# A change to a kernel

A Trainium2 kernel in Tile. Each change is traced through the code before it is run; then its result is given, and at the end why.

## The inputs

From the reference program:

~~~python
D_MODEL = 2048
BATCH = 1
SEQ = 512
DEPTH = 1
PLE_DIM = 256
CHUNK = 128
SGU_GROUPS = 8
SGU_GROUP_DIM = 128
SGU_WIDTH = SGU_GROUPS * SGU_GROUP_DIM
SB_HEADS = 8
SB_HEAD_DIM = 128
SB_WIDTH = SB_HEADS * SB_HEAD_DIM
Q_BLOCK = 128
FFN_HIDDEN = ((8 * D_MODEL + 3 * 256 - 1) // (3 * 256)) * 256
EPS = 1e-6
IN_COLS = 2 * SGU_WIDTH + 3 * SB_WIDTH + 2 * D_MODEL
kernel_name = "hybrid_sgu_stickbreaking_block"
_drawn_inputs = setup_inputs
def setup_inputs(seed: int = 0) -> dict:
    key = jax.random.key(seed)
    ks = jax.random.split(key, 20)
    f = jnp.float32
    def nrm(k, shape, fan_in):
        return jax.random.normal(k, shape, f) * (fan_in ** -0.5)
    def gain(k, shape):
        return 1.0 + 0.05 * jax.random.normal(k, shape, f)
    return {
        "x": jax.random.normal(ks[0], (BATCH, SEQ, D_MODEL), f),
        "p": jax.random.normal(ks[1], (DEPTH, BATCH, SEQ, PLE_DIM), f),
        "attn_norm_g": gain(ks[2], (DEPTH, D_MODEL)),
        "w_in": nrm(ks[3], (DEPTH, D_MODEL, IN_COLS), D_MODEL),
        "sgu_norm_g": gain(ks[4], (DEPTH, SGU_GROUPS, SGU_GROUP_DIM)),
        "w_s": nrm(ks[5], (DEPTH, SGU_GROUPS, CHUNK, CHUNK), CHUNK),
        "b_s": 1.0 + 0.1 * jax.random.normal(ks[6], (DEPTH, SGU_GROUPS, CHUNK), f),
        "q_norm_g": gain(ks[7], (DEPTH, SB_HEAD_DIM)),
        "k_norm_g": gain(ks[8], (DEPTH, SB_HEAD_DIM)),
        "w_up_a": nrm(ks[9], (DEPTH, SGU_WIDTH, D_MODEL), SGU_WIDTH),
        "w_up_b": nrm(ks[10], (DEPTH, SB_WIDTH, D_MODEL), SB_WIDTH),
        "w_o": nrm(ks[11], (DEPTH, D_MODEL, D_MODEL), D_MODEL),
        "ffn_norm_g": gain(ks[12], (DEPTH, D_MODEL)),
        "w_ffn_in": nrm(ks[13], (DEPTH, D_MODEL, 2 * FFN_HIDDEN), D_MODEL),
        "w_ffn_out": nrm(ks[14], (DEPTH, FFN_HIDDEN, D_MODEL), FFN_HIDDEN),
        "ple_norm_g": gain(ks[15], (DEPTH, D_MODEL)),
        "w_ple_gate": nrm(ks[16], (DEPTH, D_MODEL, D_MODEL), D_MODEL),
        "w_ple": nrm(ks[17], (DEPTH, PLE_DIM, D_MODEL), PLE_DIM),
    }
def setup_inputs(seed=0):
    import zlib
    import numpy as np
    out = dict(_drawn_inputs(seed))
    spreads = {}
    factors = {'sgu_norm_g': 5.143, 'q_norm_g': 7.316, 'k_norm_g': 7.445, 'ple_norm_g': 22.925}
    for name, (base, spread) in spreads.items():
        noise = np.random.default_rng([zlib.crc32(name.encode()), seed]).standard_normal(out[name].shape)
        drawn = base * np.exp(spread * noise) if base else spread * noise
        out[name] = __import__('jax').numpy.asarray(drawn.astype(out[name].dtype))
    for name, factor in factors.items():
        out[name] = (out[name] * factor).astype(out[name].dtype)
    return out
~~~

## The kernel

This version passes the check below.

~~~python
import heapq
from contextlib import ExitStack, contextmanager
import numpy as np
import concourse.bass as bass
import concourse.tile as tile
from concourse import mybir
from concourse.masks import make_identity
from concourse._compat import with_exitstack
F32 = mybir.dt.float32
F32R = mybir.dt.float32r
AF = mybir.ActivationFunctionType
ALU = mybir.AluOpType
AX = mybir.AxisListType
PSUM = bass.MemoryType.PSUM
P = 128
T = 512
NT = T // P
D = 2048
KU = D // (2 * P)
HID = 5632
KH = HID // P
HEADS = 8
GROUPS = 8
PLE = 256
EPS = 1e-6
CH = 6
M1, M2, M3, M4, M5, M6, M7 = (1, 1), (2, 5), (5, 3), (6, 4), (0, 6), (4, 0), (3, 2)
@with_exitstack
def hybrid_layer(
    ctx: ExitStack,
    tc: tile.TileContext,
    xT: bass.AP,
    pT: bass.AP,
    gains: bass.AP,
    w_in: bass.AP,
    wsT: bass.AP,
    b_s: bass.AP,
    w_up_a: bass.AP,
    w_up_b: bass.AP,
    w_o: bass.AP,
    w_ffn_in: bass.AP,
    w_ffn_out: bass.AP,
    w_gate: bass.AP,
    w_ple: bass.AP,
    outT: bass.AP,
):
    nc = tc.nc
    consts = ctx.enter_context(tc.tile_pool(name="consts", bufs=1))
    wp = ctx.enter_context(tc.tile_pool(name="wp", bufs=3))
    keep = ctx.enter_context(tc.tile_pool(name="keep", bufs=1))
    tmp = ctx.enter_context(tc.tile_pool(name="tmp", bufs=2))
    psm = ctx.enter_context(tc.tile_pool(name="psm", bufs=2, space=PSUM))
    psa = ctx.enter_context(tc.tile_pool(name="psa", bufs=1, space=PSUM))
    names = iter(range(1 << 30))
    def nm(s):
        return f"{s}_{next(names)}"
    def wide():
        return wider()[:, :1024]
    def wider():
        return tmp.tile([P, 1280], F32, tag="out", name=nm("out"))
    def small_bank():
        return psa.tile([P, T], F32, tag="small", name=nm("small"))
    banks = iter(range(1 << 30))
    count = iter(range(1 << 30))
    psr = psa.tile([P, T], F32, name="psr")
    def bank():
        tag = ("psy", "psp", "psq")[next(banks) % 3]
        return psm.tile([P, T], F32, tag=tag, name=nm(tag))
    clock = [0]
    waiting = []
    newest = {}
    def mark(instruction):
        newest[instruction.ins.engine] = instruction.ins.name
    def after(n, fn):
        heapq.heappush(waiting, (clock[0] + n, next(names), fn))
    def traced():
        return nc.cur_bb.bb.instructions
    def tick():
        clock[0] += 1
        if not (waiting and waiting[0][0] <= clock[0]):
            return
        last = traced()[-1]
        while waiting and waiting[0][0] <= clock[0]:
            heapq.heappop(waiting)[2]()
        for i in reversed(traced()):
            if i is last:
                break
            if i.engine in newest:
                tc.add_manual_dep(
                    i, newest[i.engine],
                    mybir.DependencyInfo(mybir.DependencyClass.NoSync,
                                         mybir.DependencyReason.DATA),
                    reason="in its place among the units")
    def beside(steps, first=1):
        def step():
            n = next(steps, None)
            if n is not None:
                after(n, step)
        after(first, step)
    def finish_waiting():
        while waiting:
            clock[0] = max(clock[0], waiting[0][0])
            heapq.heappop(waiting)[2]()
    def split_into(hi, lo, src):
        return (nc.scalar.activation(hi, src, AF.Copy),
                nc.vector.tensor_tensor(out=lo, in0=src, in1=hi.bitcast(F32), op=ALU.subtract))
    def mm3(ps, sh, sl, mh, ml, start, stop):
        nc.tensor.matmul(ps, sh, mh, start=start, stop=False)
        nc.tensor.matmul(ps, sh, ml, start=False, stop=False)
        return nc.tensor.matmul(ps, sl, mh, start=False, stop=stop)
    def operands(hi, lo, sums, raw, n, dve_sums):
        if dve_sums:
            nc.vector.tensor_tensor(out=sums[:, : dve_sums * n], in0=raw[:, : dve_sums * n],
                                    in1=raw[:, n : (dve_sums + 1) * n], op=ALU.add)
        nc.gpsimd.tensor_tensor(out=sums[:, dve_sums * n : 3 * n],
                                in0=raw[:, dve_sums * n : 3 * n],
                                in1=raw[:, (dve_sums + 1) * n : 4 * n], op=ALU.add)
        last = nc.gpsimd.tensor_tensor(out=sums[:, 3 * n : 5 * n], in0=raw[:, : 2 * n],
                                       in1=raw[:, 2 * n : 4 * n], op=ALU.subtract)
        split_into(hi[:, 5 * n : 7 * n], lo[:, 5 * n : 7 * n], raw[:, n : 3 * n])
        for i in (last, *split_into(hi[:, : 5 * n], lo[:, : 5 * n], sums[:, : 5 * n])):
            mark(i)
    weight_pools = [(wp, i) for i in range(3)]
    def weight_slot():
        pool, i = weight_pools.pop(0)
        weight_pools.append((pool, i))
        return (pool.tile([P, 7 * P], F32R, tag=f"whi{i}", name=nm("whi"), bufs=1),
                pool.tile([P, 7 * P], F32R, tag=f"wlo{i}", name=nm("wlo"), bufs=1),
                pool.tile([P, 5 * P], F32, tag=f"wsum{i}", name=nm("wsum"), bufs=1))
    @contextmanager
    def more_weights(n):
        with tc.tile_pool(name=nm("more"), bufs=1) as pool:
            weight_pools.extend((pool, i) for i in range(n))
            yield
            weight_pools[:] = [w for w in weight_pools if w[0] is not pool]
    def weight_unit(src):
        raw = wp.tile([P, 4 * P], F32, tag="raw", name=nm("raw"), bufs=4)
        nc.sync.dma_start(out=raw, in_=src)
        hi, lo, sums = weight_slot()
        operands(hi, lo, sums, raw, P, 0)
        return hi, lo
    def weight_plain(src, cols):
        raw = wp.tile([P, 4 * P], F32, tag="raw", name=nm("raw"), bufs=4)
        nc.sync.dma_start(out=raw[:, :cols], in_=src)
        hi, lo, _ = weight_slot()
        split_into(hi[:, :cols], lo[:, :cols], raw[:, :cols])
        return hi, lo
    def activation_unit(k, raw):
        hi = keep.tile([P, 7 * 256], F32R, tag=f"fh{k}", name=nm("fh"))
        lo = keep.tile([P, 7 * 256], F32R, tag=f"fl{k}", name=nm("fl"))
        sums = tmp.tile([P, 5 * 256], F32, tag="out", name=nm("xsum"))
        operands(hi, lo, sums, raw, 256, 2)
        return hi, lo
    class Pair:
        def __init__(self, beside=False):
            self.y = psm.tile([P, T], F32, tag="psy", name=nm("psy"))
            self.p = psm.tile([P, T], F32, tag="psp", name=nm("psp"))
            self.q = psm.tile([P, T], F32, tag="psq", name=nm("psq"))
            if beside:
                self.r = small_bank()[:, :256]
            else:
                i = next(count) % 2
                self.r = psr[:, 256 * i : 256 * (i + 1)]
        def add(self, src, unit, start, stop):
            wh, wl = weight_unit(src)
            xh, xl = unit
            for ps, first, last, (w, x) in (
                (self.y[:, :256], 1, 0, M3), (self.y[:, 256:], 0, 1, M1), (self.r, 1, 1, M2),
                (self.p[:, :256], 1, 0, M5), (self.p[:, 256:], 0, 1, M7),
                (self.q[:, :256], 1, 0, M6), (self.q[:, 256:], 0, 1, M4),
            ):
                ws, ms = slice(w * P, (w + 1) * P), slice(x * 256, (x + 1) * 256)
                mark(mm3(ps, wh[:, ws], wl[:, ws], xh[:, ms], xl[:, ms],
                         start and bool(first), stop and bool(last)))
            tick()
        def out(self, o=None):
            t = wider()
            m2 = t[:, 1024:]
            if o is None:
                o = t[:, :1024]
            m00, m01, m10, m11 = (o[:, 256 * i : 256 * (i + 1)] for i in range(4))
            nc.scalar.activation(o[:, :T], self.y, AF.Copy)
            nc.scalar.activation(m11, self.r, AF.Copy)
            nc.scalar.activation(m2, self.r, AF.Copy)
            nc.vector.tensor_tensor(out=m10, in0=m00, in1=self.y[:, 256:], op=ALU.add)
            nc.vector.tensor_tensor(out=o[:, :T], in0=o[:, :T], in1=self.p, op=ALU.add)
            nc.vector.tensor_tensor(out=m01, in0=m01, in1=self.p[:, :256], op=ALU.subtract)
            nc.vector.tensor_tensor(out=o[:, T:], in0=o[:, T:], in1=self.q, op=ALU.subtract)
            nc.vector.tensor_tensor(out=m01, in0=m01, in1=self.q[:, 256:], op=ALU.subtract)
            nc.gpsimd.tensor_tensor(out=m10, in0=m10, in1=m2, op=ALU.subtract)
            return o
    def pairs(srcs, units):
        ps = [Pair(i > 0) for i, _ in enumerate(srcs)]
        n = len(units)
        for k in range(n):
            for p, src in zip(ps, srcs):
                p.add(src[:, k * 4 * P : (k + 1) * 4 * P], units[k](), k == 0, k == n - 1)
        return ps
    def lazy(make):
        made = []
        def get():
            if not made:
                made.append(make())
            return made[0]
        return get
    def phase_pairs(srcs, units):
        todo = list(srcs)
        head, todo = todo[:2], todo[2:]
        for p in pairs(head, units):
            yield p
        for s in todo:
            yield pairs([s], units)[0]
    nc.scalar.preload_act_table_set("natural_log_exp_and_others")
    ng = gains.shape[1]
    res = [keep.tile([P, 1024], F32, tag=f"res{k}", name=nm("res")) for k in range(KU)]
    for k in range(KU):
        nc.sync.dma_start(out=res[k], in_=xT[k])
    gcol = consts.tile([P, ng], F32, name="gcol")
    nc.sync.dma_start(out=gcol, in_=gains)
    g_attn, g_ffn, g_ple, g_sgu, g_q, g_k = 0, 16, 32, 48, 56, 57
    ident = consts.tile([P, P], F32, name="ident")
    make_identity(nc, ident)
    ones = consts.tile([P, P], F32, name="ones")
    nc.vector.memset(ones, 1.0)
    tri = consts.tile([P, P], F32, name="tri")
    nc.gpsimd.affine_select(out=tri, in_=ones, pattern=[[-1, P]], compare_op=ALU.is_gt,
                            fill=0.0, base=0, channel_multiplier=1)
    expo = consts.tile([P, 8], F32, name="expo")
    nc.vector.memset(expo, -0.5)
    def inv_rms(src_ps, n, count):
        ms = tmp.tile([P, 8], F32, tag="ms", name=nm("ms"))[:, :n]
        nc.vector.tensor_scalar(out=ms, in0=src_ps, scalar1=1.0 / count, scalar2=EPS,
                                op0=ALU.mult, op1=ALU.add)
        r = tmp.tile([P, 8], F32, tag="rr", name=nm("rr"), bufs=4)[:, :n]
        nc.gpsimd.tensor_tensor(out=r, in0=ms, in1=expo[:, :n], op=ALU.pow)
        return r
    def spread(cols):
        ps = small_bank()
        for t in range(NT):
            diag = tmp.tile([P, P], F32, tag="diag", name=nm("diag"))
            nc.vector.tensor_scalar(out=diag, in0=ident, scalar1=cols[:, t : t + 1], scalar2=None,
                                    op0=ALU.mult)
            nc.tensor.matmul(ps[:, t * P : (t + 1) * P], ones, diag, start=True, stop=True)
        return ps
    def square_add(res, acc, k):
        sq = wide()
        if k == KU - 1:
            for i in range(2):
                s = slice(i * T, (i + 1) * T)
                nc.scalar.activation(sq[:, s], res[k][:, s], AF.Square)
            return [acc, sq[:, :T], sq[:, T:]]
        nc.scalar.activation(sq, res[k], AF.Square)
        if k == 0:
            nc.vector.tensor_tensor(out=acc, in0=sq[:, :T], in1=sq[:, T:], op=ALU.add)
        else:
            for i in range(2):
                nc.vector.tensor_tensor(out=acc, in0=acc, in1=sq[:, i * T : (i + 1) * T],
                                        op=ALU.add)
    def norm_rows(parts):
        ps = small_bank()
        for t in range(NT):
            for i, q in enumerate(parts):
                nc.tensor.matmul(ps[:, t : t + 1], q[:, t * P : (t + 1) * P], ones[:, 0:1],
                                 start=i == 0, stop=i == len(parts) - 1)
        r = inv_rms(ps[:, :NT], NT, D)
        row = tmp.tile([P, T], F32, tag="row", name=nm("row"), bufs=1)
        nc.scalar.activation(row, spread(r), AF.Copy)
        return row
    def normed(res, k, row, gi, h):
        for i in range(2):
            s = slice(i * T, (i + 1) * T)
            c = gi + 2 * k + i
            nc.vector.scalar_tensor_tensor(out=h[:, s], in0=res[k][:, s], scalar=gcol[:, c : c + 1],
                                           in1=row, op0=ALU.mult, op1=ALU.mult)
        return h
    ple_spill = {}
    def ple_pairs(lo, hi):
        with tc.tile_pool(name="emb", bufs=1) as emb:
            ple_products(emb, lo, hi)
    def ple_products(emb, lo, hi):
        ps_p = []
        for k in range(PLE // P):
            raw = emb.tile([P, T], F32, tag=f"pr{k}", name=nm("pr"))
            nc.sync.dma_start(out=raw, in_=pT[k])
            h = emb.tile([P, T], F32R, tag=f"ph{k}", name=nm("ph"))
            l = emb.tile([P, T], F32R, tag=f"pl{k}", name=nm("pl"))
            split_into(h, l, raw)
            ps_p.append((h, l))
        for j in range(lo, hi):
            wh, wl = weight_plain(w_ple[j], 4 * P)
            o = wide()
            for i in range(2):
                ps = bank()
                for k in range(2):
                    s = slice((2 * i + k) * P, (2 * i + k + 1) * P)
                    mm3(ps, wh[:, s], wl[:, s], *ps_p[k], k == 0, k == 1)
                nc.scalar.activation(o[:, i * T : (i + 1) * T], ps, AF.Copy)
            d = tc.dram_tile([P, 1024], F32, name=nm("ple"))
            nc.sync.dma_start(out=d, in_=o)
            ple_spill[j] = d
    with tc.tile_pool(name="nrm1", bufs=1) as nrm:
        acc = nrm.tile([P, T], F32, tag="acc", name=nm("acc"))
        for k in range(KU):
            parts = square_add(res, acc, k)
        row = norm_rows(parts)
        ple_pairs(0, 4)
    xs = [lazy(lambda k=k, row=row, r=res: activation_unit(k, normed(r, k, row, g_attn, r[k])))
          for k in range(KU)]
    Y_A, Y_B = 0, 4
    gate_spill = {}
    with tc.tile_pool(name="att", bufs=1) as att:
        def a_tile(tag, n=T, bufs=None):
            return att.tile([P, n], F32, tag=tag, name=nm(tag), bufs=bufs)
        def column_rms(o):
            sq = wide()
            nc.scalar.activation(sq, o, AF.Square)
            ps = small_bank()
            for c in range(8):
                nc.tensor.matmul(ps[:, c : c + 1], sq[:, c * P : (c + 1) * P], ones[:, 0:1],
                                 start=True, stop=True)
            return inv_rms(ps[:, :8], 8, P)
        def q_prep(o):
            yield 2
            rq = column_rms(o)
            nc.vector.tensor_scalar(out=rq, in0=rq, scalar1=float(P) ** -0.5, scalar2=None,
                                    op0=ALU.mult)
            for h in range(2):
                yield 3
                s = slice(h * T, (h + 1) * T)
                ps = spread(rq[:, 4 * h : 4 * h + 4])
                nc.vector.scalar_tensor_tensor(out=o[:, s], in0=o[:, s],
                                               scalar=gcol[:, g_q : g_q + 1], in1=ps,
                                               op0=ALU.mult, op1=ALU.mult)
        def k_prep(o, got):
            yield 3
            got.append(column_rms(o))
            nc.vector.tensor_scalar(out=o, in0=o, scalar1=gcol[:, g_k : g_k + 1], scalar2=None,
                                    op0=ALU.mult)
        def flip(o, h):
            ps = small_bank()
            for t in range(NT):
                nc.tensor.transpose(ps[:, t * P : (t + 1) * P],
                                    o[:, h * T + t * P : h * T + (t + 1) * P], ident)
            return ps
        def v_prep(o, v):
            for h in range(2):
                yield 2
                nc.scalar.activation(v[:, h * T : (h + 1) * T], flip(o, h), AF.Copy)
        def attention(rnd, qT, kT, got, v):
            state = {}
            yield 1
            rk = got[0]
            def stage_a(h, j):
                n = (NT - j) * P
                r = rk[:, 4 * h + j : 4 * h + j + 1]
                z = small_bank()[:, :n]
                c = h * T + j * P
                nc.tensor.matmul(z, kT[:, c : c + P], qT[:, c : (h + 1) * T], start=True, stop=True)
                l = a_tile("l")[:, :n]
                nc.scalar.activation(l, z, AF.Abs, scale=r)
                zs = a_tile("zs", bufs=2)[:, :n]
                nc.vector.tensor_scalar(out=zs, in0=z, scalar1=r, scalar2=None, op0=ALU.mult)
                nc.scalar.activation(l, l, AF.Exp, scale=-1.0)
                nc.scalar.activation(l, l, AF.Ln, bias=1.0)
                w = a_tile(f"w{j}", n)
                nc.vector.scalar_tensor_tensor(out=w, in0=zs, scalar=0.0, in1=l,
                                               op0=ALU.min, op1=ALU.subtract)
                nc.vector.scalar_tensor_tensor(out=zs, in0=zs, scalar=0.0, in1=l,
                                               op0=ALU.max, op1=ALU.add)
                nc.gpsimd.affine_select(out=zs[:, :P], in_=zs[:, :P], pattern=[[1, P]],
                                        compare_op=ALU.is_gt, fill=0.0, base=0,
                                        channel_multiplier=-1)
                state[h, j] = zs, w
            def stage_b(h, j):
                n = (NT - j) * P
                sp, w = state.pop((h, j))
                later = state.get((h, "later"))
                tp = small_bank()[:, :n]
                nc.tensor.matmul(tp, tri, sp, start=True, stop=j == NT - 1)
                if j < NT - 1:
                    nc.tensor.matmul(tp[:, P:], ones, later[:, (j + 1) * P :], start=False,
                                     stop=True)
                nc.vector.tensor_tensor(out=w, in0=w, in1=tp, op=ALU.subtract)
                if j == NT - 1:
                    later = a_tile("later")
                    state[h, "later"] = later
                if j > 0:
                    c = (j + 1) * P
                    nc.gpsimd.tensor_copy(later[:, j * P : c], sp[:, :P])
                    if j < NT - 1:
                        nc.vector.tensor_tensor(out=later[:, c:], in0=later[:, c:], in1=sp[:, P:],
                                                op=ALU.add)
                nc.scalar.activation(w, w, AF.Exp)
                nc.gpsimd.affine_select(out=w[:, :P], in_=w[:, :P], pattern=[[1, P]],
                                        compare_op=ALU.is_gt, fill=0.0, base=0,
                                        channel_multiplier=-1)
                state[h, "w", j] = w
            def finish(h):
                y = small_bank()
                for j in range(NT):
                    c = h * T + j * P
                    nc.tensor.matmul(y[:, j * P :], v[:, c : c + P], state.pop((h, "w", j)),
                                     start=j == 0, stop=j == NT - 1)
                nc.scalar.activation(res[Y_B + rnd][:, h * T : (h + 1) * T], y, AF.Copy)
            for h in range(2):
                stage_a(h, 3)
                yield 2
                stage_a(h, 2)
                yield 1
                stage_b(h, 3)
                yield 1
                stage_a(h, 1)
                yield 1
                stage_b(h, 2)
                yield 1
                stage_a(h, 0)
                yield 1
                stage_b(h, 1)
                yield 2
                stage_b(h, 0)
                yield 2
                finish(h)
                yield 1
        def sgu_v(rnd, o):
            for h in range(2):
                g = 2 * rnd + h
                ws = a_tile("w3", P)
                nc.sync.dma_start(out=ws, in_=wsT[g])
                nc.gpsimd.affine_select(out=ws, in_=ws, pattern=[[1, P]], compare_op=ALU.is_ge,
                                        fill=0.0, base=0, channel_multiplier=-1)
                bb = a_tile("w2", 2 * P)[:, :P]
                nc.sync.dma_start(out=bb, in_=b_s[g : g + 1, :].broadcast_to([P, P]))
                yield 2
                gv = a_tile("l")
                gv3 = gv.rearrange("p (n c) -> p n c", c=P)
                ps = flip(o, h)
                nc.vector.tensor_copy(gv, ps)
                sq = a_tile("later")
                nc.scalar.activation(sq, ps, AF.Square)
                ssq = tmp.tile([P, 8], F32, tag="ms", name=nm("ssq"))[:, :NT]
                nc.vector.tensor_reduce(out=ssq, in_=sq.rearrange("p (n c) -> p n c", c=P),
                                        op=ALU.add, axis=AX.X)
                rr = inv_rms(ssq, NT, P)
                nc.vector.tensor_tensor(out=gv3, in0=gv3,
                                        in1=rr.unsqueeze(2).to_broadcast([P, NT, P]), op=ALU.mult)
                yield 3
                mp = small_bank()
                for t in range(NT):
                    s = slice(t * P, (t + 1) * P)
                    nc.tensor.matmul(mp[:, s], gv[:, s], ws, start=True, stop=True)
                nc.vector.scalar_tensor_tensor(
                    out=o[:, h * T : (h + 1) * T].rearrange("p (n t) -> p n t", t=P),
                    in0=mp.rearrange("p (n t) -> p n t", t=P),
                    scalar=gcol[:, g_sgu + g : g_sgu + g + 1],
                    in1=bb.unsqueeze(1).to_broadcast([P, NT, P]),
                    op0=ALU.mult, op1=ALU.add)
        first_unit = {"u": 0, "s": 4, "q": 8, "k": 12, "v": 16, "a": 20, "b": 28}
        order = []
        for rnd in range(4):
            order += [("q", rnd), ("k", rnd), ("v", rnd), ("a", 2 * rnd), ("b", 2 * rnd),
                      ("a", 2 * rnd + 1), ("b", 2 * rnd + 1)]
        order += [(c[0], int(c[1])) for c in "s0 s1 u0 s2 u1 s3 u2 u3".split()]
        made = phase_pairs([w_in[first_unit[w] + i] for w, i in order], xs)
        res = []
        for (w, i), pr in zip(order, made):
            if not res:
                res += [keep.tile([P, 1024], F32, tag=f"res{k}", name=nm("y")) for k in range(KU)]
            if w == "q":
                qT = pr.out(a_tile("q", 1024))
                beside(q_prep(qT))
            elif w == "k":
                kT, got = pr.out(a_tile("k", 1024)), []
                beside(k_prep(kT, got))
            elif w == "v":
                v = a_tile("v", 1024)
                beside(v_prep(pr.out(), v))
                beside(attention(i, qT, kT, got, v), 5)
            elif w == "s":
                o = pr.out(res[Y_A + i])
                nc.scalar.activation(o, o, AF.Gelu_apprx_tanh)
                beside(sgu_v(i, o))
            elif w == "u":
                o = pr.out()
                nc.scalar.activation(o, o, AF.Gelu_apprx_tanh)
                nc.vector.tensor_tensor(out=res[Y_A + i], in0=o, in1=res[Y_A + i], op=ALU.mult)
            else:
                o = pr.out()
                d = tc.dram_tile([P, 1024], F32, name=nm("gsp"))
                nc.sync.dma_start(out=d, in_=o)
                gate_spill[w, i] = d
        finish_waiting()
    ys = [lazy(lambda k=k, r=res[k]: activation_unit(k, r)) for k in range(KU)]
    with tc.tile_pool(name="mrg", bufs=2) as mrg:
        merged = [None] * KU
        part = {}
        def weigh(b, j, pr):
            s = mrg.tile([P, 1024], F32, tag="sig", name=nm("sig"), bufs=5)
            nc.sync.dma_start(out=s, in_=gate_spill[b, j])
            after(1, lambda: nc.scalar.activation(s, s, AF.Sigmoid))
            o = pr.out()
            def scale():
                nc.vector.tensor_tensor(out=s, in0=s, in1=o, op=ALU.mult)
                if b == "a":
                    part[j] = s
                else:
                    merged[j] = keep.tile([P, 1024], F32, tag=f"res{j}", name=nm("m"))
                    pa = part.pop(j)
                    nc.vector.tensor_tensor(out=merged[j][:, :T], in0=pa[:, :T], in1=s[:, :T],
                                            op=ALU.add)
                    nc.gpsimd.tensor_tensor(out=merged[j][:, T:], in0=pa[:, T:], in1=s[:, T:],
                                            op=ALU.add)
            after(3, scale)
        for j, pr in enumerate(pairs([w_up_a[0], w_up_a[1]], ys[:4])):
            weigh("a", j, pr)
        for c in "a2 b0 b1 a3 b2 b3 a4 b4 a5 b5 a6 b6 a7 b7".split():
            b, j = c[0], int(c[1])
            w, y = (w_up_a, ys[:4]) if b == "a" else (w_up_b, ys[4:])
            weigh(b, j, pairs([w[j]], y)[0])
        finish_waiting()
    ms = [lazy(lambda k=k: activation_unit(k, merged[k])) for k in range(KU)]
    nrm = ctx.enter_context(tc.tile_pool(name="nrm2", bufs=1))
    acc = nrm.tile([P, T], F32, tag="acc", name=nm("acc"))
    res = []
    for j, pr in enumerate(phase_pairs([w_o[j] for j in range(KU)], ms)):
        x1 = keep.tile([P, 1024], F32, tag=f"res{j}", name=nm("x1"))
        nc.sync.dma_start(out=x1, in_=xT[j])
        nc.vector.tensor_tensor(out=x1, in0=x1, in1=pr.out(), op=ALU.add)
        res.append(x1)
        parts = square_add(res, acc, j)
    ple_pairs(4, 6)
    row = norm_rows(parts)
    with tc.tile_pool(name="hid", bufs=1) as hp:
        def ffn_unit(k, row):
            h = hp.tile([P, 1024], F32, tag=f"h{CH - 1 - k % 2}", name=nm("hn"))
            return activation_unit(k, normed(res, k, row, g_ffn, h))
        xs = [lazy(lambda k=k, row=row: ffn_unit(k, row)) for k in range(KU)]
        acc = nrm.tile([P, T], F32, tag="acc", name=nm("acc"))
        made = phase_pairs([w_ffn_in[m] for m in range(KH)], xs)
        for c in range(0, KH, CH):
            nh = min(CH, KH - c)
            hid = []
            for i in range(nh):
                o = next(made).out()
                nc.scalar.activation(o[:, :T], o[:, :T], AF.Silu)
                nc.vector.tensor_tensor(out=o[:, :T], in0=o[:, :T], in1=o[:, T:], op=ALU.mult)
                h = hp.tile([P, 1024], F32R, tag=f"h{i}", name=nm("h"))
                hi, lo = h[:, :T], h[:, T:]
                split_into(hi, lo, o[:, :T])
                hid.append((hi, lo))
            def block(ps, pieces, k):
                wh, wl = pieces[k // 4]
                s = slice((k % 4) * P, (k % 4 + 1) * P)
                mm3(ps, wh[:, s], wl[:, s], *hid[k], k == 0, k == nh - 1)
            for m in range(2 * KU):
                ps = bank()
                pieces = []
                for k in range(0, nh, 4):
                    n = min(4, nh - k) * P
                    pieces.append(weight_plain(
                        w_ffn_out[m][:, (c + k) * P : (c + k) * P + n], n))
                for k in range(nh):
                    block(ps, pieces, k)
                x2 = res[m // 2][:, (m % 2) * T : (m % 2 + 1) * T]
                nc.vector.tensor_tensor(out=x2, in0=x2, in1=ps, op=ALU.add)
                if c + nh == KH and m % 2 == 1:
                    parts = square_add(res, acc, m // 2)
    ple_pairs(6, 8)
    row = norm_rows(parts)
    emb = ctx.enter_context(tc.tile_pool(name="emb", bufs=2))
    def gate_unit(k, row):
        h = emb.tile([P, 1024], F32, tag="e", name=nm("hn"))
        return activation_unit(k, normed(res, k, row, g_ple, h))
    xs = [lazy(lambda k=k, row=row: gate_unit(k, row)) for k in range(KU)]
    ctx.enter_context(more_weights(1))
    for j, pr in enumerate(phase_pairs([w_gate[j] for j in range(KU)], xs)):
        e = emb.tile([P, 1024], F32, tag="e", name=nm("e"))
        nc.sync.dma_start(out=e, in_=ple_spill[j])
        o = pr.out()
        if j == KU - 1:
            for i in range(2):
                s = slice(i * T, (i + 1) * T)
                nc.scalar.activation(o[:, s], o[:, s], AF.Sigmoid)
                nc.vector.tensor_tensor(out=o[:, s], in0=o[:, s], in1=e[:, s], op=ALU.mult)
                nc.vector.tensor_tensor(out=o[:, s], in0=o[:, s], in1=res[j][:, s], op=ALU.add)
                nc.sync.dma_start(out=outT[j][:, s], in_=o[:, s])
            break
        def gate(o=o):
            nc.scalar.activation(o, o, AF.Sigmoid)
        after(2, gate)
        def last(j=j, e=e, o=o):
            nc.vector.tensor_tensor(out=o, in0=o, in1=e, op=ALU.mult)
            nc.vector.tensor_tensor(out=o, in0=o, in1=res[j], op=ALU.add)
            nc.sync.dma_start(out=outT[j], in_=o)
        after(4, last)
    finish_waiting()
def _pairs(w):
    k, m = w.shape
    w = w.reshape(k // 256, 2, P, m // 256, 2, P)[:, ::-1]
    return np.ascontiguousarray(w.transpose(3, 2, 0, 4, 1, 5)).reshape(m // 256, P, 2 * k)
def _row_tiles(w, cols):
    k, m = w.shape
    return np.ascontiguousarray(
        w.reshape(k // P, P, m // cols, cols).transpose(2, 1, 0, 3)
    ).reshape(m // cols, P, (k // P) * cols)
def _tile_pairs(xT):
    k, t = xT.shape
    return np.ascontiguousarray(
        xT.reshape(k // 256, 2, P, t).transpose(0, 2, 1, 3)).reshape(k // 256, P, 2 * t)
def kernel(x, p, attn_norm_g, w_in, sgu_norm_g, w_s, b_s, q_norm_g, k_norm_g,
           w_up_a, w_up_b, w_o, ffn_norm_g, w_ffn_in, w_ffn_out,
           ple_norm_g, w_ple_gate, w_ple):
    import concourse.bacc as bacc
    from concourse.bass_utils import run_bass_kernel_spmd
    a = {k: np.asarray(v) for k, v in dict(
        x=x, p=p, attn_norm_g=attn_norm_g, w_in=w_in, sgu_norm_g=sgu_norm_g, w_s=w_s, b_s=b_s,
        q_norm_g=q_norm_g, k_norm_g=k_norm_g, w_up_a=w_up_a, w_up_b=w_up_b, w_o=w_o,
        ffn_norm_g=ffn_norm_g, w_ffn_in=w_ffn_in, w_ffn_out=w_ffn_out, ple_norm_g=ple_norm_g,
        w_ple_gate=w_ple_gate, w_ple=w_ple).items()}
    def cols(g):
        return g.reshape(-1, P).T
    ffn = a["w_ffn_in"][0].reshape(D, 2, KH, P).transpose(0, 2, 1, 3).reshape(D, 2 * HID)
    ple = _row_tiles(a["w_ple"][0], P)
    arrays = {
        "xT": _tile_pairs(a["x"][0].T),
        "pT": np.ascontiguousarray(a["p"][0, 0].T).reshape(PLE // P, P, T),
        "gains": np.ascontiguousarray(np.concatenate(
            [cols(a[n][0]) for n in ("attn_norm_g", "ffn_norm_g", "ple_norm_g", "sgu_norm_g",
                                     "q_norm_g", "k_norm_g")], axis=1)),
        "w_in": _pairs(a["w_in"][0]),
        "wsT": np.ascontiguousarray(a["w_s"][0].transpose(0, 2, 1)),
        "b_s": np.ascontiguousarray(a["b_s"][0]),
        "w_up_a": _pairs(a["w_up_a"][0]),
        "w_up_b": _pairs(a["w_up_b"][0]),
        "w_o": _pairs(a["w_o"][0]),
        "w_ffn_in": _pairs(ffn),
        "w_ffn_out": _row_tiles(a["w_ffn_out"][0], P),
        "w_gate": _pairs(a["w_ple_gate"][0]),
        "w_ple": np.ascontiguousarray(
            ple.reshape(KU, 2, P, 2 * P).transpose(0, 2, 1, 3)).reshape(KU, P, 4 * P),
    }
    nc = bacc.Bacc("TRN2", target_bir_lowering=False, num_devices=1,
                   dynamic_dma_scratch_size=1024)
    args = [nc.dram_tensor(n, v.shape, mybir.dt.from_np(v.dtype), kind="ExternalInput").ap()
            for n, v in arrays.items()]
    args.append(nc.dram_tensor("outT", (KU, P, 1024), F32, kind="ExternalOutput").ap())
    with tile.TileContext(nc) as tc:
        hybrid_layer(tc, *args)
    r = run_bass_kernel_spmd(nc, [arrays], core_ids=[0])
    out = r.results[0]["outT"].reshape(KU, P, 2, T).transpose(0, 2, 1, 3).reshape(D, T)
    return np.ascontiguousarray(out.T)[None]
~~~

## The check

Each version is built for the chip and then run in the instruction-level simulator with its race detector on. The run must end, and the outputs must be finite and agree with the reference within bounds. A version can fail by a data race, a semaphore race, a deadlock, NaN or inf, wrong values, a read of memory that it has not written, or a refusal by the build. The simulator fills memory that was never written with NaN and refuses most reads of bytes that still belong to an earlier tile. Tile gives a tile its slot at its first write; tiles of one tag take their slots in the order in which the code first writes them, while other ready work may be reordered; a deadlock over slots is found when the kernel is built.

## Change 1, to the kernel above

~~~diff
--- before.py
+++ after.py
@@ -23,7 +23,8 @@
 GROUPS = 8
 PLE = 256
 EPS = 1e-6
-CH = 6
+CHUNKS = (8, 7, 7)
+LEAD = 4
 M1, M2, M3, M4, M5, M6, M7 = (1, 1), (2, 5), (5, 3), (6, 4), (0, 6), (4, 0), (3, 2)
 @with_exitstack
 def hybrid_layer(
@@ -79,15 +80,15 @@
         clock[0] += 1
         if not (waiting and waiting[0][0] <= clock[0]):
             return
-        last = traced()[-1]
+        last, units = traced()[-1], dict(newest)
         while waiting and waiting[0][0] <= clock[0]:
             heapq.heappop(waiting)[2]()
         for i in reversed(traced()):
             if i is last:
                 break
-            if i.engine in newest:
+            if i.engine in units:
                 tc.add_manual_dep(
-                    i, newest[i.engine],
+                    i, units[i.engine],
                     mybir.DependencyInfo(mybir.DependencyClass.NoSync,
                                          mybir.DependencyReason.DATA),
                     reason="in its place among the units")
@@ -145,9 +146,9 @@
         hi, lo, _ = weight_slot()
         split_into(hi[:, :cols], lo[:, :cols], raw[:, :cols])
         return hi, lo
-    def activation_unit(k, raw):
-        hi = keep.tile([P, 7 * 256], F32R, tag=f"fh{k}", name=nm("fh"))
-        lo = keep.tile([P, 7 * 256], F32R, tag=f"fl{k}", name=nm("fl"))
+    def activation_unit(k, raw, pool=keep):
+        hi = pool.tile([P, 7 * 256], F32R, tag=f"fh{k}", name=nm("fh"), bufs=1)
+        lo = pool.tile([P, 7 * 256], F32R, tag=f"fl{k}", name=nm("fl"), bufs=1)
         sums = tmp.tile([P, 5 * 256], F32, tag="out", name=nm("xsum"))
         operands(hi, lo, sums, raw, 256, 2)
         return hi, lo
@@ -529,41 +530,42 @@
         parts = square_add(res, acc, j)
     ple_pairs(4, 6)
     row = norm_rows(parts)
-    with tc.tile_pool(name="hid", bufs=1) as hp:
+    hidden = [tc.dram_tile([P, 1024], F32, name=nm("hid")) for _ in range(KH // 2)]
+    with tc.tile_pool(name="hid", bufs=2) as hp:
         def ffn_unit(k, row):
-            h = hp.tile([P, 1024], F32, tag=f"h{CH - 1 - k % 2}", name=nm("hn"))
+            h = hp.tile([P, 1024], F32, tag="h", name=nm("hn"))
             return activation_unit(k, normed(res, k, row, g_ffn, h))
+        def hidden_unit(u):
+            h = hp.tile([P, 1024], F32, tag="h", name=nm("h"))
+            nc.sync.dma_start(out=h, in_=hidden[u])
+            slot = (u + KU) % (KU + 1)
+            return activation_unit(slot, h, keep if slot < KU else hp)
         xs = [lazy(lambda k=k, row=row: ffn_unit(k, row)) for k in range(KU)]
+        hs = [lazy(lambda u=u: hidden_unit(u)) for u in range(KH // 2)]
+        def soon(units, free):
+            for i, u in enumerate(units):
+                after(max(i - free + LEAD, 1), u)
         acc = nrm.tile([P, T], F32, tag="acc", name=nm("acc"))
         made = phase_pairs([w_ffn_in[m] for m in range(KH)], xs)
-        for c in range(0, KH, CH):
-            nh = min(CH, KH - c)
-            hid = []
-            for i in range(nh):
+        for m in range(KH):
+            if m == KH - 1:
+                soon(hs[:CHUNKS[0]], 1)
+            o = next(made).out()
+            nc.scalar.activation(o[:, :T], o[:, :T], AF.Silu)
+            nc.vector.tensor_tensor(out=o[:, :T], in0=o[:, :T], in1=o[:, T:], op=ALU.mult)
+            nc.sync.dma_start(out=hidden[m // 2][:, (m % 2) * T : (m % 2 + 1) * T], in_=o[:, :T])
+        c = 0
+        for i, n in enumerate(CHUNKS):
+            made = phase_pairs([w_ffn_out[j][:, c * 4 * P : (c + n) * 4 * P] for j in range(KU)],
+                               hs[c : c + n])
+            c += n
+            for j in range(KU):
+                if j == KU - 1 and c < KH // 2:
+                    soon(hs[c : c + CHUNKS[i + 1]], KU + 1 - n)
                 o = next(made).out()
-                nc.scalar.activation(o[:, :T], o[:, :T], AF.Silu)
-                nc.vector.tensor_tensor(out=o[:, :T], in0=o[:, :T], in1=o[:, T:], op=ALU.mult)
-                h = hp.tile([P, 1024], F32R, tag=f"h{i}", name=nm("h"))
-                hi, lo = h[:, :T], h[:, T:]
-                split_into(hi, lo, o[:, :T])
-                hid.append((hi, lo))
-            def block(ps, pieces, k):
-                wh, wl = pieces[k // 4]
-                s = slice((k % 4) * P, (k % 4 + 1) * P)
-                mm3(ps, wh[:, s], wl[:, s], *hid[k], k == 0, k == nh - 1)
-            for m in range(2 * KU):
-                ps = bank()
-                pieces = []
-                for k in range(0, nh, 4):
-                    n = min(4, nh - k) * P
-                    pieces.append(weight_plain(
-                        w_ffn_out[m][:, (c + k) * P : (c + k) * P + n], n))
-                for k in range(nh):
-                    block(ps, pieces, k)
-                x2 = res[m // 2][:, (m % 2) * T : (m % 2 + 1) * T]
-                nc.vector.tensor_tensor(out=x2, in0=x2, in1=ps, op=ALU.add)
-                if c + nh == KH and m % 2 == 1:
-                    parts = square_add(res, acc, m // 2)
+                nc.vector.tensor_tensor(out=res[j], in0=res[j], in1=o, op=ALU.add)
+                if c == KH // 2:
+                    parts = square_add(res, acc, j)
     ple_pairs(6, 8)
     row = norm_rows(parts)
     emb = ctx.enter_context(tc.tile_pool(name="emb", bufs=2))
@@ -633,7 +635,7 @@
         "w_up_b": _pairs(a["w_up_b"][0]),
         "w_o": _pairs(a["w_o"][0]),
         "w_ffn_in": _pairs(ffn),
-        "w_ffn_out": _row_tiles(a["w_ffn_out"][0], P),
+        "w_ffn_out": _pairs(a["w_ffn_out"][0]),
         "w_gate": _pairs(a["w_ple_gate"][0]),
         "w_ple": np.ascontiguousarray(
             ple.reshape(KU, 2, P, 2 * P).transpose(0, 2, 1, 3)).reshape(KU, P, 4 * P),
~~~

### Trace

1. Hunks in order.
 - Constants: `CH` goes; `CHUNKS = (8, 7, 7)` and `LEAD = 4` come.
 - `tick`: the manual edges now use a snapshot `units = dict(newest)` taken before the callbacks.
 - `activation_unit`: gains `pool=keep` and `bufs=1` on tags `fh{k}`, `fl{k}`.
 - FFN: 22 DRAM tiles `hidden`; pool `hid` with tag `h` (bufs 2) and `fh8`/`fl8`; 44 input pairs store half tiles to DRAM; the output product becomes Pairs over three chunks; `block`, `bank()` and `weight_plain` leave this phase.
 - Host: `w_ffn_out` is packed by `_pairs`.

2. `tick`. Callbacks may now run `operands`, which calls `mark`. With the old loop an instruction could get an edge to itself or to a later one. With `units` taken beside `last = traced()[-1]`, every edge goes from a newly traced instruction to one traced before `last`. Edges therefore point backward only. The sync engine is never in `newest`, so the DMA of `hidden_unit` gets no such edge. For older callbacks that mark nothing the result is the same dictionary.

3. Space. The old `hid` pool held h0..h5 at 4096 B each, 24576 B. The new one holds 2 × 4096 = 8192, plus fh8 and fl8 at 7 × 256 × 4 = 7168 each: 8192 + 14336 = 22528 B. That is smaller at the same stack depth. `bufs=1` equals the default of `keep`.

4. Slots. `slot = (u + KU) % (KU + 1)` is (u+8)%9. Chunk 0, u 0..7: slots 8,0,1,2,3,4,5,6. Chunk 1, u 8..14: 7,8,0,1,2,3,4. Chunk 2, u 15..21: 5,6,7,8,0,1,2. Lengths 8+7+7 = 22 = KH // 2. No slot repeats within a chunk. Slot 8 takes `hp`, the others `keep`.

5. Question: does an early unit overwrite a slot whose readers are traced later, giving a slot deadlock? `soon(hs[:8], 1)` runs at m = 43, before `next(made)`. The head yields m = 0 and 1 together; every later m makes its own pair on its `next`, so the eight ticks of m = 43 follow. Unit i fires at tick max(i-1+4, 1) = i+3. u=0 at tick 3, slot 8, never used before. u=1 at tick 4, slot 0, last read by the add k=0 before tick 1. u=5 at tick 8, slot 4, read before tick 5. u=6 and u=7 fire at ticks 9 and 10, the two adds of k=0 in chunk 0; slots 5 and 6 are finished. Each rewrite follows its last read in the trace.

6. Chunk 0 to 1: `soon(hs[8:15], 1)` at j = 7, with 8 ticks. u=8, slot 7, tick 3: last held `xs[7]`, finished. u=9, slot 8, tick 4: read at k=0. u=10, slot 0, tick 5: read at k=1. u=13, slot 3, tick 8: read at k=4. u=14, slot 4, tick 9: read at k=5. All backward.

7. Chunk 1 to 2: `soon(hs[15:22], 2)`, with 7 ticks; unit i at i+2. u=15 slot 5 at tick 2 and u=16 slot 6 at tick 3 hold chunk 0 tiles, finished. u=17 slot 7 at tick 4: k=0. u=18 slot 8 at tick 5: k=1. u=19 slot 0 at tick 6: k=2. u=20 slot 1 at tick 7: k=3. u=21 slot 2 at tick 8, the first add of chunk 2: k=4 done. Nothing remains in `waiting` when `hp` closes.

8. Is a unit needed before its callback? `units[k]()` goes through `lazy`, so whichever call comes first builds it and the other returns the pair. All callbacks due in a chunk fire by its k=0, in rising u, so the order of tag `h` is also by u.

9. Tag `out` (bufs 2): `sums` in a callback is written and read inside `operands`. No `o` is live over a later `next(made)`: in the m loop it ends in the store, in the chunk loop in the add to `res[j]`. The last `square_add` returns slices of an `out` tile, kept over `ple_pairs(6, 8)`. Its two outputs also need slots of the tag; the held tile leaves one, and each `o` is freed by its spill DMA, which does not wait for `norm_rows`. That closes without a cycle.

10. DRAM. `hidden[m // 2][:, (m % 2) * T : ...]` receives both halves at m = 2u and 2u+1. The earliest read, u=0, is traced in m = 43 after m = 0, 1; u=7 needs m = 14, 15; u=21 needs m = 42, 43 and is read in chunk 1's last pair. Nothing unwritten is read. The Trainium skill (DMA: Bandwidth & Descriptors) says a queue does not order a DMA reading what an earlier one wrote; a completion wait is needed. These are `tc.dram_tile` tiles, whose dependencies are tracked and given semaphores, as `gate_spill` and `ple_spill` also rely on. Both sides are F32, so no cast on HWDGE.

11. Layout. `_pairs` of (5632, 2048) gives (8, P, 11264). The slice c·512:(c+n)·512 ends at 22·512 = 11264 for chunk 2, and `pairs` cuts 512 columns for k < n. Row block kk pairs rows kk·256 + {0, 128} + p, reversed by `[:, ::-1]`, as for every other Pair weight. The hidden tile holds block 2u in the left half and 2u+1 in the right, the same form as `_tile_pairs`. Output columns of pair j are 256j + {0, 128} + p, matching `res[j]`. Slices of `hs` and weights are evaluated before `c += n`, so `c` is not bound late; `i` in `CHUNKS[i + 1]` is the chunk index and `soon` has its own `i`. At i = 2 the guard `c < KH // 2` is false.

12. PSUM. The question is `start` clearing a partner's bits. By the Trainium skill (PSUM — Partial Sum Buffer), a matmul with `start` clears the bits of the whole bank on the quadrants it writes. In `y`, `p`, `q` the left half starts and the right half then overwrites on clear bits. `r` starts in half of `psr`; the other half's group, of the previous non-beside pair, has stopped by then, and finished data stays. Only one pair of each head uses `psr`; the other takes `small_bank()`, which no FFN callback touches. Eight banks as before.

13. Residual and norm. `res[j]` is read by `normed` in m = 0/1 and first changed in chunk 0. Each chunk adds its whole partial product once. `square_add` runs only when c == 22, j 0..7, with `acc` written at j = 0 after the previous `acc` was consumed by `norm_rows`. Among the added instructions, those on gpsimd have SBUF F32 operands, and PSUM is read only on ACT/DVE inside `out`.

14. Precision. The FFN output now uses the seven-product form with the hi/lo split, as `w_o` and `w_ffn_in` do. The chunk sums are kept in F32. The added error is small rounding, though `ple_norm_g` enlarges it before the sigmoid.

15. Weighing. No step leaves a fault. The riskiest new access is the early rewrite of `fh`/`fl` slots; it is closed by `after(max(i - free + LEAD, 1), u)`, which puts each rewrite at least two ticks behind the last read. What remains is rounding and scheduler behaviour not shown. The forecast is a pass.

Verdict before the run: it passes the check (chance of passing: 89 in 100).

### Result

The version passed the check.

## Why change 1 passed

A near version deadlocked:

~~~text
DeadlockException: Deadlock detected!
Tile h_4290_28144 (needed by I-28145, InstDMACopy from kernel.py::540) is waiting for a slot of tag 'h' of pool 'hid' (bufs=2); all of that tag's slots are held by h_4274_28056, h_4282_28100.
Tile whi_4347_28430 (needed by I-28435, InstActivation from kernel.py::106) is waiting for a slot of tag 'whi0' of pool 'wp' (bufs=1); all of that tag's slots are held by whi_4327_28310.
Tile whi_4351_28462 (needed by I-28467, InstActivation from kernel.py::106) is waiting for a slot of tag 'whi1' of pool 'wp' (bufs=1); all of that tag's slots are held by whi_4335_28354.
[cut]
~~~

From that version to this one:

~~~diff
--- before.py
+++ after.py
@@ -81,5 +81,5 @@
         if not (waiting and waiting[0][0] <= clock[0]):
             return
-        last = traced()[-1]
+        last, units = traced()[-1], dict(newest)
         while waiting and waiting[0][0] <= clock[0]:
             heapq.heappop(waiting)[2]()
@@ -87,7 +87,7 @@
             if i is last:
                 break
-            if i.engine in newest:
+            if i.engine in units:
                 tc.add_manual_dep(
-                    i, newest[i.engine],
+                    i, units[i.engine],
                     mybir.DependencyInfo(mybir.DependencyClass.NoSync,
                                          mybir.DependencyReason.DATA),
~~~

The change is the first here whose waiting callbacks call `operands`, and `operands` calls `mark`, which rewrites `newest` while `tick` is still popping callbacks. The place most likely to break is therefore the edge loop in `tick`. `last, units = traced()[-1], dict(newest)` freezes the targets before any callback runs, so every edge from a callback instruction points at work already traced.

The near version used `newest[i.engine]` after the callbacks. By the code, the GpSimd `last` and the two instructions of the final `split_into` then get an edge to themselves. The earlier GpSimd sum and the earlier split get edges to later instructions. None of these can be scheduled.

The message fits. `InstDMACopy` waits for tag `h` of pool `hid`, with bufs=2, both held by `h_4274_28056` and `h_4282_28100`. Among the printed lines only `hidden_unit` fills an `h` tile by DMA. Its readers are the `operands` instructions, so no slot is released. The `whi0` and `whi1` waits are likely downstream: their holders' matmuls cannot proceed. The message does not name an edge.

The rule comes from the code: an ordering edge must not put an instruction behind itself or behind work that depends on it; pointing every edge backward in the trace, as `units` does, is how this version keeps to it. The two versions differ only in that snapshot and its use. Tile found the deadlock while building.

On a chip. No chip run of this version is shown, and a pass in the simulator leaves that open.

The trace in hindsight. The forecast was right. Step 2 decided it: it saw that the old loop could give "an edge to itself or to a later one". One detail there is false: targets are not all "traced before `last`", since the matmul marked just ahead of `tick()` is `last` itself; the edge is still backward.

Step 10 is false where u=21 "is read in chunk 1's last pair". That pair has 7 ticks and u=21 fires at tick 8, in chunk 2's first add, as step 7 says.

The slot counts of steps 4 to 7 and the 22528 B recount correctly. The pass settles the doubts on rounding and scheduling for this check only. Step 15 ranked the slot rewrites as riskiest, while the near run broke on the edges.

To carry over. When deferred callbacks begin to update the table that supplies ordering targets, check that the targets are captured before the callbacks run, or an instruction may be ordered behind itself or a later one.
